# A change to a kernel

A Trainium2 kernel in raw Bass. Each change is traced through the code before it is run; then its result is given, and at the end why.

## The inputs

From the reference program:

~~~python
D_MODEL = 1024
BATCH = 1
SEQ = 512
DEPTH = 2
CHUNK = 64
HEAD_DIM = 64
ROPE_THETA = 10000.0
EPS = 1e-6
NEG = -1e30
SWA_WINDOW = 128
SWA_CHUNKS = SWA_WINDOW // CHUNK
SWA_Q_HEADS = 8
SWA_KV_HEADS = 2
SWA_GROUP = SWA_Q_HEADS // SWA_KV_HEADS
SWA_WIDTH = SWA_Q_HEADS * HEAD_DIM
SWA_KV_WIDTH = SWA_KV_HEADS * HEAD_DIM
SSM_WIDTH = 256
SSM_GROUP_CH = 16
SSM_GROUPS = SSM_WIDTH // SSM_GROUP_CH
SSM_STATE = 64
SSM_DT_MIN = 1e-3
SSM_DT_MAX = 1e-1
FOX_HEADS = 4
FOX_WIDTH = FOX_HEADS * HEAD_DIM
FOX_BLOCK = 128
MIX_WIDTH = SWA_WIDTH + SSM_WIDTH + FOX_WIDTH
D_FF = 2816
IN_SIZES = (SWA_WIDTH, SWA_KV_WIDTH, SWA_KV_WIDTH, SSM_WIDTH, FOX_WIDTH, FOX_WIDTH, FOX_WIDTH, FOX_HEADS)
IN_WIDTH = sum(IN_SIZES)
IN_SPLITS = tuple(int(s) for s in np.cumsum(IN_SIZES)[:-1])
MIX_SPLITS = (SWA_WIDTH, SWA_WIDTH + SSM_WIDTH)
kernel_name = "hymba_swa_s5_fox_macaron_trunk"
~~~

The reference program's inputs, by name, type and shape:

~~~text
x: float32 [1, 512, 1024]
norm_gains: float32 [2, 6, 1024]
ffn1_gate: float32 [2, 1024, 2816]
ffn1_up: float32 [2, 1024, 2816]
ffn1_down: float32 [2, 2816, 1024]
w_in: float32 [2, 1024, 1796]
swa_sinks: float32 [2, 8]
ssm_lambda_re: float32 [2, 16, 64]
ssm_lambda_im: float32 [2, 16, 64]
ssm_log_dt: float32 [2, 16]
ssm_b_re: float32 [2, 16, 64, 16]
ssm_b_im: float32 [2, 16, 64, 16]
ssm_c_re: float32 [2, 16, 16, 64]
ssm_c_im: float32 [2, 16, 16, 64]
ssm_d: float32 [2, 256]
ssm_glu_w: float32 [2, 256, 256]
ssm_glu_b: float32 [2, 256]
fox_f_bias: float32 [2, 4]
mix_norm_gain: float32 [2, 1024]
w_out: float32 [2, 1024, 1024]
ffn2_gate: float32 [2, 1024, 2816]
ffn2_up: float32 [2, 1024, 2816]
ffn2_down: float32 [2, 2816, 1024]
~~~

## The kernel

This version passes the check below. Parts that the changes do not touch are left out, as marked.

~~~python
from contextlib import ExitStack
import numpy as np
import concourse.bass as bass
from concourse import mybir
F32 = mybir.dt.float32
F32R = mybir.dt.float32r
BF16 = mybir.dt.bfloat16
I32 = mybir.dt.int32
ALU = mybir.AluOpType
ACT = mybir.ActivationFunctionType
AX = mybir.AxisListType
P = 128
SEQ = 512
D_MODEL = 1024
DEPTH = 2
N_MLOAD = 2
D_FF = 2816
KD = D_MODEL // P
KF = D_FF // P
KH = KF // 2
TOK = SEQ // P
HD = 64
# ... lines 23 to 27 left out
EPS = 1e-6
NEG = -1e30
SCALE = HD ** -0.5
LAG_N, LAG_T, LAG_PV = 2, 3, 4
PROBS = 3
# ... lines 33 to 39 left out
SET_J = 8
# ... lines 41 to 50 left out
RAW_SLOTS, SPLIT_SLOTS = 4, 2
N_GU, N_DOWN, N_IN, N_OUT = 2 * KF, 2 * KD, 16, KD
# ... lines 53 to 55 left out
U_OUT = U_IN + N_IN
U_GU2 = U_OUT + N_OUT
U_DOWN2 = U_GU2 + N_GU
U_LAYER = U_DOWN2 + N_DOWN
STAGE_UNIT = (U_GU1, U_IN, U_GU2)
STAGE_X = (0, 1, 3)
STAGE_GAIN = (0, 2, 4)
X_SIG, X_QA, X_ROT, X_QF = 2, 3, 4, 5
# ... lines 64 to 74 left out
ITEM_CHUNKS = 4
# ... lines 76 to 83 left out
def bank_of(m):
    if m in IN_BANK0:
        return 0, IN_BANK0.index(m)
    if m in IN_BANK1:
        return 1, IN_BANK1.index(m)
    return {2: 2, 3: 3, 4: 5, 5: 6, TILE["kc0"]: 7, TILE["qc1"]: 6}[m], None
def gu_slot(u, s=1):
    if u >= 4:
        return u % 2
# ... lines 93 to 98 stand in the diff
    return (1, 0, X_ROT, X_QA)[i] if i < 4 else (i + 1) % 2
def out_bank(d):
    return (6, 1, 2, 3, 4, 5, 2, 5)[d]
def gu_pair(f):
    return f if f < 4 else f % 2
def ahead(s, i):
    pi = s % 3
    half = pi == 1 and i in (2, 3)
# ... lines 107 to 109 left out
def n_first(s):
    return 5 if s % 3 == 1 else 4
# ... lines 112 to 138 left out
def build(nc, x, norm_gains, ffn1_gate, ffn1_up, ffn1_down, w_in, swa_sinks, lam_re, lam_im, log_dt,
# ... lines 140 to 146 left out
    with ExitStack() as ctx:
        def sb(name, shape, dt=F32):
            return ctx.enter_context(nc.sbuf_tensor(name, shape, dt))
        def sem(name):
            return ctx.enter_context(nc.semaphore(name))
        hT = sb("hT", [P, KD, SEQ])
        with ExitStack() as alias:
            hrow = alias.enter_context(nc.sbuf_tensor("hrow", [P, KD, SEQ], F32))
        xl = sb("xl", [P, KD, SEQ], F32R)
        with ExitStack() as alias:
            yF = alias.enter_context(nc.sbuf_tensor("yF", [P, KD, SEQ], F32))
        xh = sb("xh", [P, KD, SEQ], F32R)
        raw = sb("raw", [P, RAW_SLOTS, KH, P])
# ... lines 160 to 166 left out
        sq = sb("sq", [P, 2, SEQ])
        acc = sb("acc", [P, SEQ])
        rstd = sb("rstd", [P, SEQ])
        prm = sb("prm", [P, R_A])
        ident = sb("ident", [P, P])
        identb = sb("identb", [P, P], BF16)
        maskb = sb("maskb", [P, K_COS - K_CAUSAL], BF16)
        ones = sb("ones", [P, P])
# ... lines 175 to 185 left out
        stat = sb("stat", [P, PROBS, 3 * ITEM_CHUNKS])
        rrow = sb("rrow", [P, TOK])
        sb("pad", [P, PAD])
        with ExitStack() as inside:
            Hh = inside.enter_context(nc.sbuf_tensor("Hh", [P, KF, SEQ], F32R))
            Hl = inside.enter_context(nc.sbuf_tensor("Hl", [P, KF, SEQ], F32R))
        with ExitStack() as alias:
            alias.enter_context(nc.sbuf_tensor("par_head", [P, 8, SEQ], F32))
            par = alias.enter_context(nc.sbuf_tensor("par", [P, 2, SEQ], F32))
            maskf = alias.enter_context(nc.sbuf_tensor("maskf", [P, K_COS - K_CAUSAL], F32))
            alias.enter_context(nc.sbuf_tensor("par_rest", [P, 12 * SEQ - (K_COS - K_CAUSAL)], F32))
            xrow = alias.enter_context(nc.sbuf_tensor("xrow", [P, KD, SEQ], F32))
        with ExitStack() as setup:
            def at(name, shape):
                return setup.enter_context(nc.sbuf_tensor(name, shape, F32))
# ... lines 201 to 257 left out
        ps = [ctx.enter_context(nc.psum_tensor(f"ps{b}", [P, SEQ], F32)) for b in range(8)]
# ... lines 259 to 262 left out
        SET_BANK = (4, 5)
        BU_BANK, POST_BANK, PRE_BANK = (6, 7), 6, 7
        DOWN = (4, 5)
# ... lines 266 to 272 stand in the diff
        w_split = sem("weight_split_ready")
        unit_done = sem("unit_multiplied")
        gu_free = sem("gate_up_banks_free")
# ... lines 276 to 279 left out
        h_lo = sem("ffn_inside_split_ready")
        sq_rdy = sem("square_of_output_ready")
        yv = sem("gained_output_ready")
# ... lines 283 to 293 left out
        y_used = sem("output_bank_used")
        post_sum = sem("post_norm_sum_ready")
        post_r = sem("post_norm_rstd_ready")
        h_new = sem("residual_tile_ready")
# ... lines 298 to 304 left out
        ln_rdy = sem("norm_logarithm_ready")
# ... lines 306 to 371 left out
        gl_v = sem("glu_step_by_vector")
        gl_a = sem("glu_step_by_scalar")
        gl_lg = sem("glu_logits_ready")
# ... lines 375 to 383 stand in the diff
        def view2(t):
            return t.rearrange("p a b -> p (a b)")
        def w_high(slot, k0, k1):
            return wh[:, slot, k0:k1, :] if slot < SPLIT_SLOTS else (whx, whq, whr, whf)[slot - SPLIT_SLOTS][:, k0:k1, :]
        def w_low(slot, k0, k1):
            return wl[:, slot, k0:k1, :] if slot < SPLIT_SLOTS else (wlx, wlq, wlr, wlf)[slot - SPLIT_SLOTS][:, k0:k1, :]
        def w_tile(high, slot, k):
            return (w_high if high else w_low)(slot, k, k + 1).rearrange("p a n -> p (a n)")
        @block.sync
        def _(sp):
# ... lines 394 to 398 left out
            sp.dma_start(par[0:96, 0, 0:P], norm_gains.rearrange("l g (k p) -> (l g k) p", p=P)).then_inc(s_in, 16)
            sp.dma_start(ident[:, :], const[:, K_ID:K_ID + P]).then_inc(s_in, 16)
            def late_params():
                sp.dma_start(par[R_LRE:R_LRE + 16, 1, 0:P],
                             lam_re.rearrange("l (t g) s -> (l t) (g s)", g=2)).then_inc(s_par, 16)
                sp.dma_start(par[R_LIM:R_LIM + 16, 1, 0:P],
                             lam_im.rearrange("l (t g) s -> (l t) (g s)", g=2)).then_inc(s_par, 16)
                sp.dma_start(par[R_LDT:R_LDT + 16, 1, P:P + 2],
                             log_dt.rearrange("l (t g) -> (l t) g", g=2)).then_inc(s_par, 16)
                sp.dma_start(par[R_B:R_B + 16, 1, 0:P], mix_gain.rearrange("l (k p) -> (l k) p", p=P)).then_inc(s_par, 16)
                sp.dma_start(par[R_B + 16:R_C, 1, 0:P], glu_b.rearrange("l (k p) -> (l k) p", p=P)).then_inc(s_par, 16)
                sp.dma_start(maskf[:, :], const[:, K_CAUSAL:K_COS]).then_inc(s_par, 16)
            def load(n, slot, dst, src):
                sp.wait_ge(w_split, n + 1)
                sp.sem_inc(sp_gate, 1)
# ... lines 414 to 419 stand in the diff
                    for i in range(4):
                        if i == 2:
                            x_half(1)
                        if i:
                            load(i, i, raw[:, i, 0:KD, :], columns((gate, up)[i % 2], l, slice(i // 2 * P, i // 2 * P + P)))
                    late_params()
                with sp.Fori(1 if first else 0, KF // 2) as j:
# ... lines 427 to 432 stand in the diff
                        load(l * U_LAYER + j * 4 + base_down + i, i, raw[:, i, :, :],
                             down[bass.ds(l, 1), rows, bass.ds(j * (2 * P) + (i // 2) * P, P)]
                             .rearrange("a (k p) f -> p (a k) f", p=P))
            def mixer_params(l):
                sp.wait_ge(y_used, l * (3 * KD) + KD + 2)
                sp.dma_start(view2(cosr[:, :, :]), const[:, K_COS:K_ALL]).then_inc(m_load, 16)
                sp.dma_start(gluw[:, :, :], glu_w[bass.ds(l, 1)].rearrange("a (k p) n -> p (a k) n", p=P)).then_inc(m_load, 16)
            for l in range(DEPTH):
                ffn_loads(l, U_GU1, U_DOWN1, ffn1_gate, ffn1_up, ffn1_down)
                for m, (_, c0) in enumerate(COLS):
# ... lines 443 to 446 left out
                    for h in range(nu):
                        u = u0 + h
                        load(l * U_LAYER + U_IN + u, u % 4, raw[:, u % 4, 0:nk, :],
                             w_in[bass.ds(l, 1), h * nk * P:(h + 1) * nk * P, c0:c0 + P]
                             .rearrange("a (k p) f -> p (a k) f", p=P))
                with sp.Fori(0, N_OUT // 4) as j:
                    for i in range(4):
                        load(l * U_LAYER + j * 4 + U_OUT + i, i, raw[:, i, 0:KD, :],
# ... lines 455 to 464 stand in the diff
            pe.wait_ge(dve_c, 1)
            for _ in range(SPIN_START):
                pe.matmul(ps[0][:, 0:P], ones[:, :], ones[:, :], start=True, stop=True, skip_group_check=True)
            def turn_x(k):
                if k >= 4:
                    pe.wait_ge(s_in2[1], 16)
                    pe.wait_ge(h_new, k - 3)
# ... lines 472 to 477 left out
            def turn_params():
                pe.wait_ge(s_set, 1)
                pe.wait_ge(h_new, 4)
                pe.transpose(ps[7][:, 0:R_C], par[0:R_C, 1, 0:P], ident[0:R_C, 0:R_C]).then_inc(s_set2, 1)
            pe.wait_ge(s_in, 16 * 2)
            pe.transpose(ps[3][:, 0:96], par[0:96, 0, 0:P], ident[0:96, 0:96]).then_inc(s_set2, 1)
# ... lines 484 to 497 left out
            def first_four(cols, xn, s):
                seen = set()
                order = FIRST if s else FIRST0
                if s:
                    for cols_h in (FIRST_HALF, SECOND_HALF):
                        first = cols_h is FIRST_HALF
                        for k in range(HALVED):
# ... lines 505 to 508 left out
                            for u in ALL4:
# ... lines 510 to 513 left out
                                pe.matmul(bank, w_tile(True, cols[u][1], k), xh[:, k, cols_h], start=(first and k == 0), stop=False,
                                          skip_group_check=True)
# ... lines 516 to 560 left out
            def post_sum_first(s):
                pe.wait_ge(sq_h0, s + 1)
                pe.matmul(ps[POST_BANK][:, FIRST_HALF], ones[:, :], sq[:, 1, FIRST_HALF], start=False, stop=True,
                          skip_group_check=True).then_inc(post_h0, 1)
            def post_sum_second(s):
                pe.wait_ge(sq_rdy, s * KD + KD)
                pe.matmul(ps[POST_BANK][:, SECOND_HALF], ones[:, :], sq[:, 1, SECOND_HALF], start=False, stop=True,
                          skip_group_check=True).then_inc(post_sum, 1)
# ... lines 569 to 590 left out
            def ffn(l, base_gu, base_down, f_ffn, d_base):
                pi = 2 * f_ffn
                tiles = l * (2 * KF) + f_ffn * KF
                n0 = l * U_LAYER + base_gu
                pe.wait_ge(gu_free, tiles + 2)
                first_four([(n0 + i, gu_slot(i, l * 3 + pi), 1) for i in range(4)], l * 4 + STAGE_X[pi], l * 3 + pi)
                for u in range(4, 8):
                    if u == 6:
                        pe.wait_ge(pre_r, l * 3 + pi + 1)
                    unit_x(n0 + u, gu_slot(u), ps[2 * gu_pair(u // 2) + u % 2][:, :])
                    if u == 4 and l * 3 + pi:
                        pre_norm(l * 3 + pi)
                def four(j, step_of, first=False):
                    for i in range(4):
                        if i % 2 == 0:
                            pe.wait_ge(gu_free, tiles + 3 + i // 2 if first else j * 2 + (tiles + i // 2 + 1))
# ... lines 607 to 619 stand in the diff
                def half_products(f, k, slot, b, cols_h):
                    bank = ps[b][:, cols_h]
                    pe.matmul(bank, wh[:, slot, k, :], Hh[:, f, cols_h], start=(f == 0), stop=False, skip_group_check=True)
                    pe.matmul(bank, wh[:, slot, k, :], Hl[:, f, cols_h], start=False, stop=False, skip_group_check=True)
                    return pe.matmul(bank, wl[:, slot, k, :], Hh[:, f, cols_h], start=False, stop=(f == KF - 1),
                                     skip_group_check=True)
                def down_halves(i, slot):
                    s = l * 3 + 2 * f_ffn
                    if i == 2:
# ... lines 629 to 631 left out
                        mm.then_inc(unit_done, 1)
# ... lines 633 to 641 left out
                    mm.then_inc(unit_done, 1)
                def down_pair(j, peeled, halves=False):
                    for i in range(4):
                        n = j * 4 + (l * U_LAYER + base_down + i)
                        if i % 2 == 0:
                            pe.wait_ge(y_used, j * 2 + (l * (3 * KD) + d_base + i // 2 + 1))
                        pe.wait_ge(w_split, n + RAW_SLOTS + 1)
                        if peeled and i < 2:
                            pe.wait_ge(h_lo, l * (2 * KF) + f_ffn * KF + (i + 1) * KH)
                        slot = down_slot(i)
                        if halves and i >= 2:
                            down_halves(i, slot)
                            continue
                        bank = ps[DOWN[i // 2]][:, :]
                        for k in range(KH):
                            f = (i % 2) * KH + k
                            pe.matmul(bank, wh[:, slot, k, :], Hh[:, f, :], start=(f == 0), stop=False)
# ... lines 659 to 712 stand in the diff
                    b, place = bank_of(m)
                    if place is not None:
                        pe.wait_ge(proj_free[b], l * len((IN_BANK0, IN_BANK1)[b]) + place + 1)
# ... lines 716 to 721 left out
                def project_part(m, q0, q1):
                    b, place = bank_of(m)
                    u = units_of(m)[0]
                    if q0 == 0:
# ... lines 726 to 730 left out
                        pe.wait_ge(w_split, base + u + RAW_SLOTS + 1)
# ... lines 732 to 932 left out
                for b, cols_h in LAST:
                    bank = ps[b][:, cols_h]
                    for k in range(KD):
# ... lines 936 to 940 left out
                        mm = pe.matmul(bank, w_tile(False, slot, k), xh[:, k, cols_h], start=False, stop=(k == KD - 1),
                                       skip_group_check=True)
# ... lines 943 to 949 left out
        def _(act):
            act.dma_start(raw[:, 0, 0:KD, :], ffn1_gate[0:1, :, 0:P].rearrange("a (k p) f -> p (a k) f", p=P)).then_inc(landed[0], 16)
            def function_set(which):
                act.add_instruction(mybir.InstLoadActFuncSet(name=nc.get_next_instruction_name(),
                                                             act_func_set_id=which))
# ... lines 955 to 968 left out
            def split_unit(n, slot, nk=KD, occupant=2, k0=0):
                split(n, n // 4, n % 4, slot, nk, occupant, k0)
            def split_ahead(s, i):
                n, slot, k0, k1, since = ahead(s, i)
                split_unit(n, slot, k1, since, k0)
            def root(total, width, r, lns, ln_count, done):
                act.activation(r, total, ACT.Ln, bias=eps_t[:, :], scale=1.0 / width).then_inc(lns, 1)
                act.wait_ge(lns, ln_count)
                act.activation(r, r, ACT.Exp, scale=-0.5).then_inc(done, 1)
            def x_half(s, d, cols_h, ready, count, done):
                l, pi = s // 3, s % 3
                act.wait_ge(ready, count)
                act.activation(xh[:, d, cols_h], hT[:, d, cols_h], ACT.Copy,
                               scale=prm[:, bass.ds(l * 48 + STAGE_GAIN[pi] * KD + d, 1)]).then_inc(done, 1)
            def square_half(s, last_unit, which):
                b, cols_h = LAST[which]
                if which:
                    act.wait_ge(unit_done, last_unit + SPLIT_SLOTS + 1)
                else:
                    act.wait_ge(d_half, s + 1)
# ... lines 989 to 998 stand in the diff
                x_half(s + 1, 0, FIRST_HALF, h_new0, s * HALVED + 1, x_hi0)
                square_half(s, l * U_LAYER + STAGE_UNIT[pi] - 1, 1)
                x_half(s + 1, 1, FIRST_HALF, h_new0, s * HALVED + 2, x_hi0)
                act.wait_ge(post_sum, s + 1)
                root(ps[POST_BANK][:, SECOND_HALF], D_MODEL, rstd[:, SECOND_HALF], ln_rdy, s * 2 + 2, post_r)
                x_half(s + 1, 2, FIRST_HALF, h_new0, s * HALVED + 3, x_hi0)
            def square_in(s, d):
                if s == 0:
                    act.wait_ge(h_new, d + 1)
                if d >= 2:
                    act.wait_ge(sq_sum, s * (KD - 1) + max(1, d - 2))
                act.activation(sq[:, d % 2, :], hT[:, d, :], ACT.Square).then_inc(psq, 1)
            def pre_norm(s):
# ... lines 1012 to 1014 left out
                for d in range(HALVED, KD if s else 0):
                    act.wait_ge(h_new, s * KD + d + 1)
                    act.activation(xh[:, d, :], hT[:, d, :], ACT.Copy,
                                   scale=prm[:, bass.ds(l * 48 + STAGE_GAIN[pi] * KD + d, 1)]).then_inc(x_hi, 1)
# ... lines 1019 to 1033 left out
            def square_out(dn, last_unit, bank):
                act.wait_ge(unit_done, last_unit + SPLIT_SLOTS + 1)
                act.wait_ge(y_used, dn + 1)
                act.activation(sq[:, bank % 2, :], ps[bank][:, :], ACT.Square).then_inc(sq_rdy, 1)
            def ssm_matrix(l, step):
                act.wait_ge(z_mm, l * STEPS + step + 1)
                bank = ps[SET_BANK[step % 2]]
                if step == 0:
                    for h in range(2):
                        r = slice(64 * h, 64 * h + 64)
                        act.activation(cblk[r, :, :, 1 - h, :].rearrange("p r t c -> p (r t) c"),
                                       ident[r, 0:16].unsqueeze(1).to_broadcast([64, 2 * ST, 16]), ACT.Copy,
                                       scale=0.0).then_inc(act_c, 1)
                        for ri in range(2):
                            src = bank[r, ri * 2 * P:(ri + 1) * 2 * P].rearrange("p (t g c) -> p t g c", g=2, c=16)
                            act.activation(cblk[r, ri, :, h, :], src[:, :, h, :], ACT.Copy,
                                           scale=-1.0 if ri else 1.0).then_inc(act_c, 1)
                    for ri in range(2):
                        for h in range(2):
                            r = slice(64 * h, 64 * h + 64)
                            src = bank[r, ri * 2 * P:(ri + 1) * 2 * P].rearrange("p (t g c) -> p t g c", g=2, c=16)
                            last = act.activation(cT[r, ri, :, :], src[:, :, h, :], ACT.Copy, scale=-1.0 if ri else 1.0)
                            last.then_inc(z_ev if ri and h else act_c, 1)
                elif step <= 4:
                    if step == 2:
                        act.wait_ge(z_zero, (l + 1) * 64)
                    if step >= 3:
                        act.wait_ge(z_st[step % 2], l * 32 + 16)
# ... lines 1062 to 1071 stand in the diff
                    act.activation(sig[:, 1, :], sig[:, 0, :], ACT.Silu).then_inc(si_a, 1)
                def high(fn, b, f_slice):
                    act.wait_ge(h_full, fn + 1)
                    act.activation(Hh[:, f_slice, :], full[:, b:b + 1, :], ACT.Copy).then_inc(h_hi, 1)
                tiles = l * (2 * KF) + f_ffn * KF
                n0 = l * U_LAYER + base_gu
                for f in range(4):
                    silu(tiles + f)
                    if f == 0:
                        act.wait_ge(unit_done, n0 + 3 + SPLIT_SLOTS + 1)
# ... lines 1082 to 1086 left out
                def four(j, step_of, i0=0, free=None):
                    for i in range(i0, 4):
                        if i in step_of:
                            ssm_matrix(l, step_of[i])
                        split(j * 4 + (n0 + i), j + n0 // 4, i, gu_slot(4 + i), KD)
                        f = j * 2 + (i // 2 - 1)
                        if i % 2 == 0:
                            silu(f + tiles)
                        else:
# ... lines 1096 to 1137 stand in the diff
                    act.wait_ge(unit_done, base + units_of(m)[0] + SPLIT_SLOTS + 1)
                    if r:
                        act.wait_ge(qk_rdy, l * (1 + SWA_PAIRS) + r)
                    for q in range(4):
                        o = 32 * (q ^ 1)
                        act.activation(sig[o:o + 32, 1, :], ps[bank_of(m)[0]][32 * q:32 * q + 32, :],
                                       ACT.Copy).then_inc(swp if q == 3 else act_c, 1)
                def values(v):
                    act.wait_ge(vt_mm, l * 3 + v + 1)
                    dst = va[:, :, :] if v == 0 else vc[:, v - 1, :, :]
                    act.activation(view2(dst), ps[VT_BANK[v]][:, :], ACT.Copy).then_inc(v_rdy, 1)
                    if v == 0:
                        act.wait_ge(vs_mm, l + 1)
                        act.activation(kz[:, 2, 0:(TOK - 1) * P], ps[VS_BANK][:, 0:(TOK - 1) * P], ACT.Copy).then_inc(vs_rdy, 1)
                def forget():
                    r = slice(CUM0, P)
                    act.wait_ge(f_x, l + 1)
                    act.activation(full[r, 0, :], full[r, 1, :], ACT.Abs, bias=fbias[r, bass.ds(l, 1)]).then_inc(f_e, 1)
                    act.wait_ge(f_e, l * 2 + 1)
                    act.activation(full[r, 0, :], full[r, 0, :], ACT.Exp, scale=-1.0).then_inc(f_e, 1)
# ... lines 1158 to 1171 left out
                def exps(n):
# ... lines 1173 to 1175 left out
                    if kind == "swa":
                        for cc, _ in chunks_of(i):
                            act.activation(prob[:, b, cc * P:(cc + 1) * P], ps[S_BANK[n % 2]][:, cc * P:(cc + 1) * P], ACT.Exp,
                                           bias=stat[:, b, cc:cc + 1], accum_out=stat[:, b, 4 + cc:5 + cc]).then_inc(act_c, 1)
                        act.activation(stat[:, b, 8:12], stat[:, b, 0:4], ACT.Exp, bias=sinks[:, l, j:j + 1]).then_inc(s_exp, 1)
                    else:
                        nk = len(keys) * P
                        act.activation(prob[:, b, 0:nk], ps[S_BANK[n % 2]][:, 0:nk], ACT.Exp,
                                       bias=stat[:, b, 0:1], accum_out=stat[:, b, 2:3]).then_inc(s_exp, 1)
# ... lines 1185 to 1299 left out
            act.activation(ssm[:, 3, :], ssm[:, 2, :], ACT.Exp).then_inc(s_act0, 1)
# ... lines 1301 to 1303 left out
            for l in range(DEPTH):
                pre_norm(l * 3)
                ffn(l, U_GU1, U_DOWN1, 0, 0)
                post_norm(l * 3)
                pre_norm(l * 3 + 1)
                mixer(l)
# ... lines 1310 to 1316 stand in the diff
            steps = [0]
            def link(ins):
                steps[0] += 1
                ins.then_inc(dve_c, 1)
                dve.wait_ge(dve_c, steps[0])
            dve.sem_inc(w_split, RAW_SLOTS)
            dve.sem_inc(gu_free, 2)
            dve.sem_inc(y_used, 2)
            dve.sem_inc(proj_free[0], 1)
            dve.sem_inc(proj_free[1], 1)
            V.memset(ones[:, :], 1.0).then_inc(dve_c, 1)
            V.memset(eps_t[:, :], EPS).then_inc(dve_c, 1)
# ... lines 1329 to 1381 left out
            def low_unit(n, slot, nk=KD, k0=0):
                low(n, n % 4, slot, nk, k0)
            def low_ahead(s, i):
                n, slot, k0, k1, _ = ahead(s, i)
                low_unit(n, slot, k1, k0)
# ... lines 1387 to 1400 left out
            def out_last(l, dn, y, d, half, bank, which):
                dve.wait_ge(sq_rdy, dn + 1)
                V.tensor_scalar(y, ps[bank][:, :], prm[:, bass.ds(l * 48 + which * KD + d, 1)], half,
                                ALU.mult, ALU.mult).then_inc(yv, 1)
                dve.wait_ge(yv, dn + 1)
                dve.sem_inc(y_used, 1)
# ... lines 1407 to 1415 left out
            def out_half(s, y, half, gain, which):
                b, cols_h = LAST[which]
                if which:
                    dve.wait_ge(sq_rdy, s * KD + KD)
                else:
                    dve.wait_ge(sq_h0, s + 1)
                V.tensor_scalar(y(KD - 1, cols_h), ps[b][:, cols_h], prm[:, bass.ds(s // 3 * 48 + gain * KD + KD - 1, 1)], half,
                                ALU.mult, ALU.mult).then_inc(yv if which else yv_h0, 1)
# ... lines 1424 to 1457 left out
            def ffn(l, base_gu, base_down, f_ffn, d_base, post_gain):
                def silu(fn, b, between, late=None):
                    V.tensor_tensor(sig[:, 0, :], ps[2 * b][:, :], rstd[:, :], ALU.mult).then_inc(si_v, 1)
                    between()
                    dve.wait_ge(si_a, fn + 1)
                    V.tensor_tensor(sig[:, 1, :], sig[:, 1, :], rstd[:, :], ALU.mult).then_inc(si_v, 1)
                    if late is not None:
                        late()
                def times_up(fn, fb, b, n_up):
                    dve.wait_ge(unit_done, n_up + SPLIT_SLOTS + 1)
                    dve.wait_ge(si_v, fn * 2 + 2)
                    V.tensor_tensor(full[:, fb, :], ps[2 * b + 1][:, :], sig[:, 1, :], ALU.mult).then_inc(h_full, 1)
                    dve.wait_ge(h_full, fn + 1)
                    dve.sem_inc(gu_free, 1)
                def low_h(fn, b, f_slice):
                    dve.wait_ge(h_hi, fn + 1)
                    V.tensor_tensor(Hl[:, f_slice, :], full[:, b:b + 1, :], Hh[:, f_slice, :].bitcast(F32),
                                    ALU.subtract).then_inc(h_lo, 1)
# ... lines 1476 to 1515 left out
                def four(j, i0=0, set_up=False):
                    for i in range(i0, 4):
                        n = j * 4 + (n0 + i)
                        if set_up and j == SET_J - 1 and i == 2:
                            dve.wait_ge(z_done, l + 1)
                        low(n, i, gu_slot(4 + i), KD)
                        f = j * 2 + (i // 2 - 1)
                        fb = 1 - i // 2
                        b = 1 - i // 2
                        step = 4 * j + i - POWER_AT if set_up else -1
                        def between():
                            low_h(f + (tiles - 1), 1 - fb, bass.ds(f - 1, 1))
                            if 0 <= step < 12:
                                powers_step(step)
                        if i % 2 == 0:
                            dve.wait_ge(unit_done, n - 2 + SPLIT_SLOTS + 1)
                            silu(f + tiles, b, between)
                        else:
                            times_up(f + tiles, fb, b, n - 2)
                            if 0 <= step < 12:
                                powers_step(step)
# ... lines 1537 to 1542 left out
                fn = tiles + KF - 1
                def down_pair(j, peeled):
                    for i in range(4):
                        n = j * 4 + (l * U_LAYER + base_down + i)
                        low(n, i, down_slot(i), KH)
                        if peeled and i == 0:
                            dve.wait_ge(unit_done, l * U_LAYER + base_gu + N_GU - 2 + SPLIT_SLOTS + 1)
                            silu(fn, gu_pair(KF - 1), lambda: low_h(fn - 1, 0, bass.ds(KF - 2, 1)))
                            times_up(fn, 1, gu_pair(KF - 1), l * U_LAYER + base_gu + N_GU - 1)
                            low_h(fn, 1, bass.ds(KF - 1, 1))
                        if i % 2 == 1 and not (peeled and i == 1):
                            d = j * 2 + (i // 2 - 1)
# ... lines 1555 to 1570 stand in the diff
                def complete(m):
                    u0, nu = units_of(m)
                    dve.wait_ge(unit_done, base + u0 + nu - 1 + SPLIT_SLOTS + 1)
# ... lines 1574 to 1578 left out
                def rotate(m, r, scale, outs):
# ... lines 1580 to 1584 left out
                    for dst, rows in outs[:-1]:
                        V.tensor_tensor(dst, sig[rows, 0, :], sig[rows, 1, :], ALU.add).then_inc(dve_c, 1)
                        steps[0] += 1
                    dst, rows = outs[-1]
                    V.tensor_tensor(dst, sig[rows, 0, :], sig[rows, 1, :], ALU.add).then_inc(qk_rdy, 1)
# ... lines 1590 to 1602 left out
                def fox_tile(m, order):
                    complete(m)
                    name = COLS[m][0]
                    dst, scale = (qf, SCALE) if name[0] == "q" else (kf, 1.0)
# ... lines 1607 to 1609 left out
                    for a in range(2):
                        rows = slice(HD * a, HD * a + HD)
# ... lines 1612 to 1787 left out
            def x_start(k):
# ... lines 1789 to 1792 left out
                V.tensor_copy(hT[:, k, :], src).then_inc(h_new, 1)
# ... lines 1794 to 1805 left out
            for l in range(DEPTH):
                ffn(l, U_GU1, U_DOWN1, 0, 0, 1)
                post_norm(l * 3, lambda d, c: yF[:, d, c], 0.5, 1)
                mixer(l)
                post_norm(l * 3 + 1, lambda d, c: yM[:, d, c], 1.0, 3)
# ... lines 1811 to 1822 stand in the diff
            def await_(semaphore, value):
                pool.wait_ge(semaphore, value)
                pool.sem_inc(pool_gate, 1)
# ... lines 1826 to 1947 left out
            for l in range(DEPTH):
# ... lines 1949 to 1982 left out
                by_chunk = mix_y[l].rearrange("m (g h) (j c) -> h (m g) j c", g=8, j=CL)
                for j in range(CL):
                    pool.dma_start(by_chunk[:, :, j, :], u8[16 * j:16 * j + 16, :, :]).then_inc(y_st, 16)
# ... lines 1986 to 1991 stand in the diff
OUT_AT = {20: (0,), 21: (1,), 22: (2,), 23: (3,), 25: (4,), 26: (5,)}
SPIN_HOLE = 8
SUM_AT_K = (3, 2)
# ... lines 1995 to 2030 left out
~~~

## The check

Each version is built for the chip and then run in the instruction-level simulator with its race detector on. The run must end, and the outputs must be finite and agree with the reference within bounds. A version can fail by a data race, a semaphore race, a deadlock, NaN or inf, wrong values, a read of memory that it has not written, or a refusal by the build. The simulator fills memory that was never written with NaN and refuses most reads of bytes that still belong to an earlier tile.

## Change 1, to the kernel above

~~~diff
--- before.py
+++ after.py
@@ -93,6 +93,8 @@
     return ((X_QF, X_SIG, X_QA, X_ROT) if s else (0, X_SIG, 1, X_QA))[u] if s % 3 == 0 else (X_QA, X_SIG, X_ROT, X_QF)[u]
 def in_slot(u):
     return (X_SIG, X_QF, X_QA, X_QA, X_ROT)[u] if u < 5 else (u + 1) % 2
+def row_slot(f):
+    return X_SIG if f == ROWS_FROM else f % 2
 def down_slot(i):
     return i % 2
 def out_slot(i):
@@ -266,7 +268,6 @@
         LAST = ((5, FIRST_HALF), (7, SECOND_HALF))
         SPIN_BANK = 4
         GLU_BANK = (5, 7)
-        ROW_BANK = ((0, 1), (2, 3), (7, 4), (5, 6))
         BRANCH = ((6, 0, 3, 4 * P), (5, 4, 5, 2 * P), (7, 6, 7, 2 * P))
         landed = [sem(f"weight_landed{i}") for i in range(RAW_SLOTS)]
         w_hi = sem("weight_hi_ready")
@@ -375,9 +376,15 @@
         gl_mm = sem("glu_multiplied")
         br_ln = sem("branch_logarithm_ready")
         br_r = sem("branch_rstd_ready")
+        row_gain = sem("gain_row_landed")
+        row_mm = sem("rows_multiplied")
+        row_y = sem("gained_rows_ready")
+        row_sq = sem("row_squares_summed")
+        row_bias = sem("first_half_of_row_sum_ready")
+        row_ln = sem("row_logarithm_ready")
+        row_r = sem("row_rstd_ready")
         s_hrow = sem("residual_rows_transposed")
         s_hcopy = sem("residual_rows_copied")
-        s_row = sem("output_rows_transposed")
         s_rowc = sem("output_rows_ready")
         s_out = sem("output_stored")
         block = ctx.enter_context(nc.Block())
@@ -414,6 +421,16 @@
                 sp.dma_start(dst, src).then_inc(landed[slot], 16)
             def columns(w, l, c0):
                 return w[bass.ds(l, 1), :, c0].rearrange("a (k p) f -> p (a k) f", p=P)
+            def row_loads(l, down):
+                def rows_of(f):
+                    return down[l, f * P:(f + 1) * P, :].rearrange("p (k n) -> p k n", n=P)
+                n = l * U_LAYER + U_DOWN2
+                for f in range(KF):
+                    load(n + f, f % 4, raw[:, f % 4, 0:KD, :], rows_of(f))
+                    if f == 7:
+                        sp.wait_ge(unit_done, l * U_LAYER + U_GU2 + N_GU + SPLIT_SLOTS)
+                        sp.dma_start(yF[:, 0:2, :].rearrange("p a n -> p (a n)"),
+                                     norm_gains[l, 5, :].unsqueeze(0).to_broadcast([P, D_MODEL])).then_inc(row_gain, 16)
             def ffn_loads(l, base_gu, base_down, gate, up, down):
                 first = l == 0 and base_gu == U_GU1
                 if first:
@@ -427,6 +444,9 @@
                     for i in range(4):
                         load(l * U_LAYER + j * 4 + base_gu + i, i, raw[:, i, 0:KD, :],
                              columns((gate, up)[i % 2], l, bass.ds(j * (2 * P) + (i // 2) * P, P)))
+                if l == DEPTH - 1 and base_gu == U_GU2:
+                    row_loads(l, down)
+                    return
                 with sp.Fori(0, KD // 2) as j:
                     for i in range(4):
                         rows = slice((i % 2) * KH * P, (i % 2 + 1) * KH * P)
@@ -455,10 +475,10 @@
                              columns(w_out, l, bass.ds(j * (4 * P) + i * P, P)))
                 ffn_loads(l, U_GU2, U_DOWN2, ffn2_gate, ffn2_up, ffn2_down)
             for t in range(TOK):
-                sp.wait_ge(s_rowc, 2 * t + 2)
-                sp.dma_start(out[0, t * P:(t + 1) * P, :],
-                             hrow[:, 2 * t:2 * t + 2, :].rearrange("p a n -> p (a n)")).then_inc(s_out, 16)
-            sp.wait_ge(s_out, 16 * TOK)
+                for half in range(2):
+                    sp.wait_ge(s_rowc, 2 * t + half + 1)
+                    sp.dma_start(out[0, t * P:(t + 1) * P, half * SEQ:(half + 1) * SEQ], hrow[:, 2 * t + half, :]).then_inc(s_out, 16)
+            sp.wait_ge(s_out, 16 * 2 * TOK)
         @block.tensor
         def _(pe):
             pe.sem_inc(unit_done, SPLIT_SLOTS)
@@ -607,13 +627,19 @@
                         unit_x(j * 4 + (n0 + i), gu_slot(4 + i), ps[2 * (i // 2) + i % 2][:, :])
                         if i in step_of:
                             ssm_matrix(l, step_of[i])
+                        if last and j * 4 + i in TURN_UNITS:
+                            residual_rows(TURN_UNITS.index(j * 4 + i))
+                last = l == DEPTH - 1 and f_ffn == 1
                 def steps(j):
                     return {u - 4 * j: step for u, step in STEP_UNIT.items()} if f_ffn == 0 else {}
                 four(2, steps(2), True)
                 if f_ffn == 0:
                     for j in range(3, SET_J):
                         four(j, steps(j))
-                with pe.Fori(3 if f_ffn else SET_J, KF // 2) as j:
+                if last:
+                    four(3, {})
+                last = False
+                with pe.Fori(4 if l == DEPTH - 1 and f_ffn else 3 if f_ffn else SET_J, KF // 2) as j:
                     four(j, {})
                 if f_ffn == 0:
                     pe.wait_ge(z_ev, (l + 1) * STEPS)
@@ -659,54 +685,53 @@
                             pe.matmul(bank, wh[:, slot, k, :], Hl[:, f, :], start=False, stop=False)
                             mm = pe.matmul(bank, wl[:, slot, k, :], Hh[:, f, :], start=False, stop=(f == KF - 1))
                         mm.then_inc(unit_done, 1)
-                last = l == DEPTH - 1 and f_ffn == 1
+                def rows_unit(f, t, half):
+                    bank = ps[2 * t + half][:, :]
+                    k0, tok = half * (KD // 2), slice(t * P, (t + 1) * P)
+                    high, low = (w(row_slot(f), k0, k0 + KD // 2).rearrange("p k n -> p (k n)") for w in (w_high, w_low))
+                    pe.matmul(bank, Hh[:, f, tok], high, start=(f == 0), stop=False, skip_group_check=True)
+                    pe.matmul(bank, Hh[:, f, tok], low, start=False, stop=False, skip_group_check=True)
+                    return pe.matmul(bank, Hl[:, f, tok], high, start=False, stop=(f == KF - 1), skip_group_check=True)
+                def rows_ready(f):
+                    pe.wait_ge(h_lo, tiles + f + 1)
+                    pe.wait_ge(w_split, n1 + f + RAW_SLOTS + 1)
+                def down_rows():
+                    pe.wait_ge(s_hcopy, KD)
+                    for f in range(2):
+                        rows_ready(f)
+                        for t in (2, 3):
+                            for half in range(2):
+                                rows_unit(f, t, half)
+                    pe.wait_ge(gu_free, tiles + KF + 2)
+                    for f in range(ROWS_FROM):
+                        rows_ready(f)
+                        for t in range(2 if f < 2 else TOK):
+                            for half in range(2):
+                                mm = rows_unit(f, t, half)
+                        mm.then_inc(unit_done, 1)
+                    for t in range(TOK):
+                        for half in range(2):
+                            for f in range(ROWS_FROM, KF):
+                                rows_ready(f)
+                                mm = rows_unit(f, t, half)
+                            mm.then_inc(row_mm, 1)
+                n1 = l * U_LAYER + base_down
+                if l == DEPTH - 1 and f_ffn:
+                    down_rows()
+                    return
                 down_pair(0, True)
-                if last:
-                    residual_rows((0, 1))
-                    down_pair(1, False)
-                    residual_rows((2, 3))
-                with pe.Fori(2 if last else 1, KD // 2 if last else KD // 2 - 1) as j:
+                with pe.Fori(1, KD // 2 - 1) as j:
                     down_pair(j, False)
-                if last:
-                    output_rows(l * (3 * KD) + d_base)
-                else:
-                    down_pair(KD // 2 - 1, False, True)
-            def residual_rows(ts):
-                pe.wait_ge(h_new, DEPTH * 3 * KD)
-                pe.wait_ge(gu_free, DEPTH * 2 * KF + 2)
-                for t in ts:
-                    if t >= 2:
-                        pe.wait_ge(s_hcopy, 2 * t - 2)
-                    for half in range(2):
-                        for k in range(4):
-                            mm = pe.transpose(ps[2 * (t % 2) + half][:, k * P:(k + 1) * P],
-                                              hT[:, 4 * half + k, t * P:(t + 1) * P], ident[:, :])
-                        mm.then_inc(s_hrow, 1)
-            def output_rows(dn):
-                def turn_y(t, half):
-                    for k in range(4):
-                        mm = pe.transpose(ps[ROW_BANK[t][half]][:, k * P:(k + 1) * P],
-                                          yF[:, 4 * half + k, t * P:(t + 1) * P], ident[:, :])
-                    mm.then_inc(s_row, 1)
-                pe.wait_ge(s_hcopy, 2 * TOK)
-                pe.wait_ge(yv, dn + 4)
-                for t in range(3):
-                    turn_y(t, 0)
-                pe.wait_ge(y_used, dn + KD + 1)
-                for t in range(TOK):
-                    pe.matmul(ps[POST_BANK][:, t:t + 1], acc[:, t * P:(t + 1) * P], ones[:, 0:1],
-                              start=(t == 0), stop=False, skip_group_check=True)
-                pe.wait_ge(sq_rdy, dn + KD)
-                for t in range(TOK):
-                    mm = pe.matmul(ps[POST_BANK][:, t:t + 1], sq[:, 1, t * P:(t + 1) * P], ones[:, 0:1],
-                                   start=False, stop=True, skip_group_check=True)
-                mm.then_inc(post_sum, 1)
-                pe.wait_ge(y_used, dn + KD + 2)
-                for t in range(3):
-                    turn_y(t, 1)
-                turn_y(3, 0)
-                pe.wait_ge(post_r, 3 * DEPTH)
-                turn_y(3, 1)
+                down_pair(KD // 2 - 1, False, True)
+            def residual_rows(batch):
+                pe.wait_ge(h_new, (DEPTH * 3 - 1) * KD)
+                pe.wait_ge(gu_free, (DEPTH * 2 - 1) * KF + 6)
+                for k in range(4 * batch, 4 * batch + 4):
+                    if k >= 4:
+                        pe.wait_ge(s_hcopy, k - 3)
+                    for t in range(TOK):
+                        mm = pe.transpose(ps[4 + k % 4][:, t * P:(t + 1) * P], hT[:, k, t * P:(t + 1) * P], ident[:, :])
+                    mm.then_inc(s_hrow, 1)
             def mixer(l):
                 base = l * U_LAYER + U_IN
                 def bank_free(m):
@@ -989,10 +1014,6 @@
                     act.wait_ge(y_used, s * KD + KD)
                 act.activation(sq[:, 1, cols_h], ps[b][:, cols_h], ACT.Square).then_inc(sq_rdy if which else sq_h0, 1)
             def post_norm(s):
-                if s + 1 == 3 * DEPTH:
-                    act.wait_ge(post_sum, s + 1)
-                    root(ps[POST_BANK][:, 0:TOK], D_MODEL, rrow[:, :], ln_rdy, s * 2 + 2, post_r)
-                    return
                 l, pi = (s + 1) // 3, (s + 1) % 3
                 act.wait_ge(post_h0, s + 1)
                 root(ps[POST_BANK][:, FIRST_HALF], D_MODEL, rstd[:, FIRST_HALF], ln_h0, s + 1, post_r0)
@@ -1062,10 +1083,10 @@
                     act.activation(evict[:, step % 2, :], bank[:, :], ACT.Copy).then_inc(z_ev, 1)
                 else:
                     act.activation(resp[:, :, :].rearrange("p g c -> p (g c)"), bank[:, 0:2 * P], ACT.Copy).then_inc(z_ev, 1)
-            def residual_rows(t):
-                for half in range(2):
-                    act.wait_ge(s_hrow, 2 * t + half + 1)
-                    act.activation(hrow[:, 2 * t + half, :], ps[2 * (t % 2) + half][:, :], ACT.Copy).then_inc(s_hcopy, 1)
+            def residual_rows(batch):
+                for k in range(4 * batch, 4 * batch + 4):
+                    act.wait_ge(s_hrow, k + 1)
+                    act.activation(hT[:, k, :], ps[4 + k % 4][:, :], ACT.Copy).then_inc(s_hcopy, 1)
             def ffn(l, base_gu, base_down, f_ffn, d_base):
                 def silu(fn):
                     act.wait_ge(si_v, fn * 2 + 1)
@@ -1096,42 +1117,62 @@
                             if i == 1 and free is not None:
                                 act.wait_ge(z_done, free)
                             high(f + tiles, 1 - i // 2, bass.ds(f, 1))
+                        if last and j * 4 + i - 2 in TURN_UNITS:
+                            residual_rows(TURN_UNITS.index(j * 4 + i - 2))
+                last = l == DEPTH - 1 and f_ffn == 1
                 def steps(j):
                     return {u + 3 - 4 * j: step for u, step in STEP_UNIT.items()} if f_ffn == 0 else {}
                 four(2, steps(2), 2)
                 if f_ffn == 0:
                     for j in range(3, SET_J):
                         four(j, steps(j), 0, l + 1 if j == SET_J - 1 else None)
-                with act.Fori(3 if f_ffn else SET_J, KF // 2) as j:
+                if last:
+                    four(3, {})
+                last = False
+                with act.Fori(4 if l == DEPTH - 1 and f_ffn else 3 if f_ffn else SET_J, KF // 2) as j:
                     four(j, {})
                 fn = tiles + KF - 1
-                def down_pair(j, peeled, rows=()):
+                def down_rows():
+                    n = l * U_LAYER + base_down
+                    for f in range(KF):
+                        if f == ROWS_FROM:
+                            act.wait_ge(h_lo, tiles + KF)
+                        split_unit(n + f, row_slot(f), KD, 4 if f > ROWS_FROM + 1 else 2)
+                        if f == 0:
+                            silu(fn)
+                            function_set(EXP_LN_SET)
+                            high(fn, 1, bass.ds(KF - 1, 1))
+                    for t in range(TOK):
+                        for half in range(2):
+                            act.wait_ge(row_mm, 2 * t + half + 1)
+                            act.activation(sq[:, half, :], ps[2 * t + half][:, :], ACT.Square,
+                                           accum_out=stat[:, 0, 2 * t + half:2 * t + half + 1]).then_inc(row_sq, 1)
+                        act.wait_ge(row_bias, t + 1)
+                        act.wait_ge(row_sq, 2 * t + 2)
+                        act.activation(rrow[:, t:t + 1], stat[:, 0, 2 * t + 1:2 * t + 2], ACT.Ln,
+                                       bias=stat[:, 1, t:t + 1], scale=1.0 / D_MODEL).then_inc(row_ln, 1)
+                        act.wait_ge(row_ln, t + 1)
+                        act.activation(rrow[:, t:t + 1], rrow[:, t:t + 1], ACT.Exp, scale=-0.5).then_inc(row_r, 1)
+                def down_pair(j, peeled):
                     for i in range(4):
                         n = j * 4 + (l * U_LAYER + base_down + i)
                         split(n, j + (l * U_LAYER + base_down) // 4, i, down_slot(i), KH)
-                        if i == 1:
-                            for t in rows:
-                                residual_rows(t)
                         if peeled and i == 0:
                             silu(fn)
                             function_set(EXP_LN_SET)
                             high(fn, 1, bass.ds(KF - 1, 1))
                         if i % 2 == 1 and not (peeled and i == 1):
                             square_out(j * 2 + (l * (3 * KD) + d_base + i // 2 - 1), n - 2, DOWN[1 - i // 2])
-                last = l == DEPTH - 1 and f_ffn == 1
+                if l == DEPTH - 1 and f_ffn:
+                    down_rows()
+                    return
                 down_pair(0, True)
-                if last:
-                    down_pair(1, False, (0, 1))
-                    down_pair(2, False, (2, 3))
-                with act.Fori(3 if last else 1, KD // 2) as j:
+                with act.Fori(1, KD // 2) as j:
                     down_pair(j, False)
                 s = l * 3 + 2 * f_ffn
-                if s + 1 < 3 * DEPTH:
-                    for i in range(n_first(s + 1)):
-                        split_ahead(s + 1, i)
-                    square_half(s, l * U_LAYER + base_down + N_DOWN - 1, 0)
-                else:
-                    square_out(l * (3 * KD) + d_base + KD - 1, l * U_LAYER + base_down + N_DOWN - 1, DOWN[1])
+                for i in range(n_first(s + 1)):
+                    split_ahead(s + 1, i)
+                square_half(s, l * U_LAYER + base_down + N_DOWN - 1, 0)
             def mixer(l):
                 base = l * U_LAYER + U_IN
                 def swap(m, r):
@@ -1310,7 +1351,8 @@
                 post_norm(l * 3 + 1)
                 pre_norm(l * 3 + 2)
                 ffn(l, U_GU2, U_DOWN2, 1, 2 * KD)
-                post_norm(l * 3 + 2)
+                if l < DEPTH - 1:
+                    post_norm(l * 3 + 2)
         @block.vector
         def _(dve):
             V = nc.vector
@@ -1555,16 +1597,41 @@
                             out_tile(l, d + (l * (3 * KD) + d_base),
                                      yF[:, bass.ds(d, 1), :].rearrange("p a n -> p (a n)"), d, 0.5,
                                      DOWN[1 - i // 2], post_gain, peeled)
+                def down_rows():
+                    n = l * U_LAYER + base_down
+                    for f in range(KF):
+                        low_unit(n + f, row_slot(f))
+                        if f == 0:
+                            dve.wait_ge(unit_done, l * U_LAYER + base_gu + N_GU - 2 + SPLIT_SLOTS + 1)
+                            silu(fn, gu_pair(KF - 1), lambda: low_h(fn - 1, 0, bass.ds(KF - 2, 1)))
+                            times_up(fn, 1, gu_pair(KF - 1), l * U_LAYER + base_gu + N_GU - 1)
+                            low_h(fn, 1, bass.ds(KF - 1, 1))
+                    dve.wait_ge(row_gain, 16)
+                    for t in range(TOK):
+                        for half in range(2):
+                            dve.wait_ge(row_mm, 2 * t + half + 1)
+                            V.scalar_tensor_tensor(hrow[:, 2 * t + half, :], ps[2 * t + half][:, :], 0.5, yF[:, half, :],
+                                                   ALU.mult, ALU.mult).then_inc(row_y, 1)
+                            if half == 0:
+                                dve.wait_ge(row_sq, 2 * t + 1)
+                                V.tensor_scalar(stat[:, 1, t:t + 1], stat[:, 0, 2 * t:2 * t + 1], 1.0 / D_MODEL, EPS,
+                                                ALU.mult, ALU.add).then_inc(row_bias, 1)
+                        dve.wait_ge(row_r, t + 1)
+                        for half in range(2):
+                            dve.wait_ge(row_y, 2 * t + half + 1)
+                            y = hrow[:, 2 * t + half, :].rearrange("p (k n) -> p k n", n=P)
+                            V.scalar_tensor_tensor(y, y, rrow[:, t:t + 1], hT[:, 4 * half:4 * half + 4, t * P:(t + 1) * P],
+                                                   ALU.mult, ALU.add).then_inc(s_rowc, 1)
+                if l == DEPTH - 1 and f_ffn:
+                    down_rows()
+                    return
                 down_pair(0, True)
                 with dve.Fori(1, KD // 2) as j:
                     down_pair(j, False)
                 s = l * 3 + 2 * f_ffn
-                if s + 1 < 3 * DEPTH:
-                    for i in range(n_first(s + 1)):
-                        low_ahead(s + 1, i)
-                    out_half(s, lambda d, c: yF[:, d, c], 0.5, post_gain, 0)
-                else:
-                    out_last(l, l * (3 * KD) + d_base + KD - 1, yF[:, KD - 1, :], KD - 1, 0.5, DOWN[1], post_gain)
+                for i in range(n_first(s + 1)):
+                    low_ahead(s + 1, i)
+                out_half(s, lambda d, c: yF[:, d, c], 0.5, post_gain, 0)
             def mixer(l):
                 base = l * U_LAYER + U_IN
                 mlink = link
@@ -1811,12 +1878,6 @@
                 ffn(l, U_GU2, U_DOWN2, 1, 2 * KD, 5)
                 if l < DEPTH - 1:
                     post_norm(l * 3 + 2, lambda d, c: yF[:, d, c], 0.5, 5)
-            dve.wait_ge(post_r, 3 * DEPTH)
-            for t in range(TOK):
-                for half in range(2):
-                    dve.wait_ge(s_row, half * 3 + t + 1 if t < 3 else 7 + half)
-                    V.scalar_tensor_tensor(hrow[:, 2 * t + half, :], ps[ROW_BANK[t][half]][:, :], rrow[:, t:t + 1],
-                                           hrow[:, 2 * t + half, :], ALU.mult, ALU.add).then_inc(s_rowc, 1)
         @block.gpsimd
         def _(pool):
             G = nc.gpsimd
@@ -1986,6 +2047,8 @@
                 await_(y_st, (l + 1) * (16 * CL))
                 pool.dma_start(us[:, :, :], mix_y[l].rearrange("m p n -> p m n")).then_inc(y_ld, 16)
 EXP_LN_SET, SILU_SET = 6, 18
+ROWS_FROM = KF - 3
+TURN_UNITS = (11, 13)
 SPIN_START = 12
 SPLIT_BEHIND = {0: (4, 5), 4: (6,), 5: (7,)}
 OUT_SPLIT_AT = {13: 0, 18: 1, 22: 2, 23: 3}
~~~

### Trace

1. Hunks in order.
- `row_slot`: f=19 uses X_SIG (2), otherwise f%2.
- `ROW_BANK` and `s_row` go. Seven semaphores come: row_gain, row_mm, row_y, row_sq, row_bias, row_ln, row_r.
- SP: `row_loads` issues 22 units of [P, 8, 128] into raw slots f%4, plus a gain row into yF[:, 0:2]. Output becomes eight half-row stores.
- PE: `residual_rows` moves into gate-up (banks 4-7). `down_rows` fills ps[2t+half], all eight banks. `output_rows` goes.
- ACT: copies into hT, `down_rows` splits, row squares and roots. The last post_norm goes.
- DVE: `down_rows` low splits, gained rows, bias, final add into hrow. The old tail goes.
- Constants: ROWS_FROM=19, TURN_UNITS=(11,13).

2. Unit numbering. U_LAYER = 44+16+16+8+44+16 = 144 and U_DOWN2 = 128, so the last n is 272 and n%4 = 0. `load(n + f, f % 4, ...)` and `low_unit`'s n%4 therefore agree. The 22 units run past U_LAYER, but no later layer follows. raw has KH=11 columns of P and eight are used.

3. Aliases. hrow is released before xl is allocated, so hrow lies on xl. Likewise yF lies on xh. Does the gain DMA overwrite an xh still being multiplied? SP waits for `unit_done` at 144+84+44+SPLIT_SLOTS = 274, one past gate-up unit 271, whose own count is 271+2+1 = 274. All xh reads are complete. Closed. DVE reads the row only after `row_gain` 16. norm_gains[l,5,:] is the gain that the old call named with 5.

4. hT turned in place. PE batch 0 comes after unit 11 and waits for `h_new` 40 and `gu_free` 3*22+6 = 72. Stage 5 makes h_new 48 in all, as `pre_norm` waits for s*KD+d+1, so 40 looks too small. PE has already run units 0 to 11 of stage 5, whose xh tiles ACT makes after those waits. The 72 also comes from DVE after it finished f=3, later in its program than the residual update. The weak wait is therefore covered.

5. Banks 4-7 belong to pairs 2 and 3. gu_free = 66+2+4 = 72 means f=0..3 are consumed; later f use banks 0-3. For k=4..7 PE waits for s_hcopy k-3, so bank 4 is reused only after k=0 is copied. ACT overwrites hT[:, k] after s_hrow k+1, which follows all four transposes of that k. The xl and xh readers of hT precede unit 11.

6. Can this block? ACT reaches batch 0 when j*4+i-2 = 11, at j=3, i=1, after splitting unit 13 (needs unit 11 done) and `high` for f=5 (needs units 10 and 11). PE increments both before its batch 0. PE batch 1 follows unit 13 and waits for s_hcopy 1, which ACT supplies directly. ACT batch 1 is at i=3, after split 15 (needs unit 13) and f=6 (units 12 and 13). There is no cycle. `last = False` precedes each Fori, so a register j never reaches `in TURN_UNITS`. The Fori starts at 4 on both engines, after the peeled j=2 and j=3.

7. down_rows on PE. It waits for s_hcopy 8, then f=0,1 fill banks 4-7. f=1 needs split 1, which ACT issues after `high(fn)`, which needs units 42 and 43 only. It then waits for gu_free tiles+24, meaning all 22 tiles consumed, before touching banks 0-3. Each bank has exactly one start at f=0 and one stop at f=21. Every bank gets each f once: banks 4-7 take f=0,1 early and skip them later through `range(2 if f < 2 else TOK)`.

8. Slots. Splits use occupant 2: row 0 overwrites slot 0 after unit 42. f=18 is slot 0, f=19 is slot 2, f=20 is slot 0 after unit 18, and f=21 is slot 1 with occupant 4, that is f=17, its true last user. f=19 to 21 stay resident through the last loop, and nothing needs their unit_done. Before f=19 ACT waits for h_lo tiles+22, so the last use of sig and full is over. The exact memory of whx and wlx is in left-out lines. Earlier stages hold X_SIG beside live squares in sq, so sq is not expected to overlap it.

9. Shapes. Stationary is Hh[:, f, tok], [128,128]; moving is four 128-blocks, 512 wide; output is one bank of [tokens, 512]. Operands are F32R on both sides. The three products are hh, hl and lh. Correct for out = HᵀW with d = half*512+n.

10. Row norm. ACT accumulates squares into stat[:,0,2t+half]. DVE forms stat[:,1,t] = sum0/1024+EPS after row_sq 2t+1. ACT takes Ln(sum1/1024+bias) after row_bias t+1 and row_sq 2t+2, then Exp with -0.5 after row_ln. DVE waits for row_r t+1 and row_y. Value: 0.5*gain*ps*r + hT, with hT[:, 4half+k, tP:] holding tokens in partitions and d in columns, matching `(k n)`. The cross waits alternate without a cycle: DVE's gained row does not need ACT, and ACT's Ln needs only the bias.

11. hrow lies on xl: PE's xl reads ended before row_mm. Each store waits for s_rowc 2t+half+1, and the final count 16*8 matches eight stores. Every stat column read was written. Removing post_norm(5), `output_rows` and the old DVE tail together removes both the waits and the increments of post_sum and post_r for that stage.

12. Same-bank readers. ACT's Square of ps[2t+half] and DVE's scalar_tensor_tensor of it both wait only for row_mm 2t+half+1. Is that a fault? The Trainium skill's PSUM page says ACT and DVE reading one bank and quadrant at the same time collide on silicon, reads against reads included. The old `out_last` put `sq_rdy` before its read. Nothing orders the two here. In memory terms, though, both only read, and neither can change the other's value: a data race needs a write. Whether the check's bank rule covers two readers is not shown. This remains open and is the main risk.

13. Weighing. Counts, slots, banks and values all close. The riskiest new write is the in-place hT copy, closed by `act.wait_ge(s_hrow, k + 1)` together with gu_free 72. The one exposed place is the unordered pair of reads in step 12. If the detector counts readers, the forecast turns to B at t=0. The forecast is that it passes, with that reservation.

Verdict before the run: it passes the check (chance of passing: 62 in 100).

### Result

The version failed with a data race.

~~~text
PsumBankConflict: PSUM bank conflict (core 0): Activation READ(ps0) and the earlier DVE READ(ps0) both use PSUM bank 0, partitions 0-31, and nothing orders them: the earlier instruction is DVE instruction #1334 and engine Activation is only synchronized with DVE instructions through #1333.
Prior Instruction I-13450 : DVE TensorScalarPtr wait:S[rows_multiplied]>=1 out=[dt.float32@hrow_set:[[4096, 128], [1, 512]]] in=[dt.float32@ps0_set:[[512, 128], [1, 512]], 0.5, dt.float32@yF_set:[[4096, 128], [1, 512]]] op0=AluOpType.mult reverse0=False op1=AluOpType.mult reverse1=False apply_transpose=False is_tensor_scalar_addr=False is_scalar_tensor_tensor=True is_tensor_tensor_scan=False negate_second_output=False  update:S[gained_rows_ready]++1
Current Instruction I-10677 : ACT Activation wait:S[rows_multiplied]>=1 out=[dt.float32@sq_set:[[1024, 128], [1, 512]], dt.float32@stat_set:[[36, 128], [1, 1]]] in=[dt.float32@ps0_set:[[512, 128], [1, 512]], 0, 1, 0] func=ActivationFunctionType.Square  update:S[row_squares_summed]++1
~~~

## Trying a fix

Step 12's open fault: on ps0, DVE #1334 and the Activation Square both wait only for rows_multiplied >= 1, while Activation is synchronized through #1333. The repair must order every pair. DVE waiting for row_sq 2t+half+1 does that for all eight banks, as out_last did with sq_rdy.

~~~diff
--- before.py
+++ after.py
@@ -1610,5 +1610,5 @@
                     for t in range(TOK):
                         for half in range(2):
-                            dve.wait_ge(row_mm, 2 * t + half + 1)
+                            dve.wait_ge(row_sq, 2 * t + half + 1)
                             V.scalar_tensor_tensor(hrow[:, 2 * t + half, :], ps[2 * t + half][:, :], 0.5, yF[:, half, :],
                                                    ALU.mult, ALU.mult).then_inc(row_y, 1)
~~~

ACT raises row_sq after its Square, which itself waited for row_mm, so DVE still follows the matmuls and now follows the other reader. ACT makes both squares of a row before waiting for row_bias, and DVE needs only those squares, so no cycle arises. The later row_sq wait becomes redundant. The remaining risk is a fault in the Ln, the final add or the stores that the stopped run had hidden; the printed waits appear to cover them. Chance of passing: 88 in 100.

The patched version passed the check.

The run confirms that DVE's wait for `row_sq` removes the conflict; the patched version was not run on a chip. It cures the fault and gives up the overlap of the two reads of one bank. The inner `dve.wait_ge(row_sq, 2 * t + 1)` stays, redundant. "DVE needs only those squares" holds, among DVE's waits on ACT, for the gained rows and the bias; the final add also waits for `row_r`, which ACT raises after DVE has raised `row_bias` for that row, so there is still no cycle.

## Why change 1 failed

The deciding rule is in the Trainium skill's PSUM page: two engines may not access one bank and quadrant at once, even to read. Before the change, DVE read an output bank only after ACT's square of it. On a chip, overlapping reads would be at risk: the page reports measured ACT and DVE read collisions that raise `PSUM_COLLISION` and return wrong data. This kernel was not run on a chip.

The trace in hindsight. Step 12 found the exact pair and cited the right page, then set the rule aside: "a data race needs a write. Whether the check's bank rule covers two readers is not shown." The result shows that the check reports such a conflict as a data race, and the page says that reads against reads are included, so no write was needed. The printed code also showed the guard: the old `out_last` has `dve.wait_ge(sq_rdy, dn + 1)` before its read of the bank, and `out_half` waits for `sq_h0` or `sq_rdy`. Step 12 mentioned the first and gave it no weight.

Step 10 had stated the missing edge, "DVE's gained row does not need ACT", only as an argument against a cycle. Step 13 then said that banks close while listing this pair as exposed.

Step 8's argument that `sq` does not overlap X_SIG is an inference, not a closing line. The other recounted numbers, 272, 274, 72 and tiles+24, hold. Step 3's phrase "one past gate-up unit 271" is loose: as the step itself adds, 274 is exactly the count at which unit 271 is done.

To carry over. When a change lets two engines access the same PSUM bank and quadrant, for instance both behind one matmul's semaphore, look for an order that makes one access follow the other's completion, since two reads collide as well. Where two engines still read the bank, a guard such as `sq_rdy` in the replaced reader needs a counterpart in the new one, in either direction.
